# A change to a kernel

A Trainium2 kernel in Tile. Each change is traced through the code before it is run; then its result is given, and at the end why.

## The inputs

From the reference program:

~~~python
D_MODEL = 1024
BATCH = 1
SEQ = 256
DEPTH = 1
N_MOD = 6
EPS = 1e-6
GM_CHUNK = 128
GM_HEAD = 128
GM_GROUPS = D_MODEL // GM_HEAD
GM_WIDTH = GM_GROUPS * GM_HEAD
SSM_INNER = 2 * D_MODEL
SSM_HEAD_DIM = 64
SSM_HEADS = SSM_INNER // SSM_HEAD_DIM
SSM_GROUPS = 8
SSM_STATE = 128
SSM_CONV = 4
SSM_CHUNK = 128
CONV_DIM = SSM_INNER + 2 * SSM_GROUPS * SSM_STATE
D_FF = 4 * D_MODEL
IN_SIZES = (GM_WIDTH, GM_WIDTH, SSM_INNER, CONV_DIM, SSM_HEADS, D_MODEL, D_MODEL)
IN_WIDTH = sum(IN_SIZES)
MOBA_HEAD_DIM = 64
MOBA_HEADS = (D_MODEL // 2) // MOBA_HEAD_DIM
MOBA_WIDTH = MOBA_HEADS * MOBA_HEAD_DIM
MOBA_BLOCK = 256
MOBA_TOPK = 3
Q_BLOCK = 128
GLA_HEADS = 4
GLA_VAL_DIM = (D_MODEL // 2) // GLA_HEADS
GLA_KEY_DIM = GLA_VAL_DIM // 2
GLA_VWIDTH = GLA_HEADS * GLA_VAL_DIM
GLA_KWIDTH = GLA_HEADS * GLA_KEY_DIM
GLA_GATE_RANK = 16
GLA_GATE_TAU = 16.0
GLA_CHUNK = 64
MIX_WIDTH = MOBA_WIDTH + GLA_VWIDTH
D_FF_2 = 256 * ((8 * D_MODEL // 3 + 255) // 256)
CONV_WIDTH = 3
def setup_inputs(seed=0):
    out = dict(first_inputs(seed))
    for name, value in second_inputs(seed + 1).items():
        if name != "x":
            out[name + "_2"] = value
    return out
def setup_inputs(seed=0):
    import zlib
    import numpy as np
    out = dict(_drawn_inputs(seed))
    spreads = {}
    factors = {'gm_norm_w': 8.0,
     'gm_bs': 3.605,
     'conv_b': 8.0,
     'd_skip': 5.008,
     'ssm_norm_w': 4.883,
     'attn_norm_g_2': 3.033,
     'b_gate_2': 2.853,
     'gla_norm_g_2': 6.55,
     'ffn_norm_g_2': 3.97,
     'conv_b_2': 4.075,
     'final_norm_g_2': 2.848}
    for name, (base, spread) in spreads.items():
        noise = np.random.default_rng([zlib.crc32(name.encode()), seed]).standard_normal(out[name].shape)
        drawn = base * np.exp(spread * noise) if base else spread * noise
        out[name] = jnp.asarray(drawn.astype(out[name].dtype))
    for name, factor in factors.items():
        out[name] = (out[name] * factor).astype(out[name].dtype)
    return out
~~~

## The kernel

This version passes the check below. Parts that the changes do not touch are left out, as marked.

~~~python
import math
from contextlib import ExitStack, contextmanager, nullcontext
import numpy as np
import concourse.bass as bass
import concourse.tile as tile
from concourse import mybir
F32 = mybir.dt.float32
F32R = mybir.dt.float32r
I32 = mybir.dt.int32
AF = mybir.ActivationFunctionType
OP = mybir.AluOpType
PSUM = bass.MemoryType.PSUM
DRAM = bass.MemoryType.DRAM
P = 128
D = 1024
S = 256
KT = 8
EPS = 1e-6
NFF2 = 2816
NUP = NFF2 // P
NT = 43
SEQ2 = [("gq", 0), ("gk", 0), ("gv", 0), ("gv", 1), ("mq", 0), ("mk", 0), ("mv", 0), ("gr", 0), ("gr", 1),
        ("mq", 1), ("mk", 1), ("mv", 1)]
TASKS = {0: "G", 1: "H", 2: "L", 5: "0", 6: "1a4", 7: "2bA5X", 8: "3Bw6", 9: "7xY", 10: "f", 11: "cd", 12: "C", 13: "Dy", 14: "z"}
AHEAD = 1
LATER = 150
LOADS = [4, "x", 0, "c", 5, 1, 6, 2, 7, 3, "w"]
LSPLIT = 11
WSAT = 0
DT1 = 5
DT2 = 6
PF = 2
POOLS = {4: "wh", 0: "wl"}
ENG = {4: 'P', 0: 'V', 5: 'P', 1: 'A', 6: 'P', 2: 'V', 7: 'A', 3: 'P'}
RATE = [1]
RB, RW, RO, RF = 1, 1, 1, 1
LAG = 1
LAGY = 1
LAGZ = 2
LAGN = 1
G2 = 400
LOG1P = [0.9999999946562916, -0.4999989264806046, 0.3332971049886665, -0.24951616262445953,
         0.19663274255283572, -0.15269667069304194, 0.1054362378740889, -0.05637361275499006,
         0.019542527222566802, -0.0031760570101515666]
COLS = [("c", 8), ("bmod", 48), ("dtb", 1), ("alog", 1), ("convw", 128), ("convb", 32), ("dsk", 16),
        ("snw", 16), ("gnw", 8), ("fnw", 8), ("ag", 8), ("glag", 4), ("ffg", 8), ("convw2", 132),
        ("convb2", 44), ("fng", 8)]
COL = {}
_o = 0
for _n, _w in COLS:
    COL[_n] = (_o, _w)
    _o += _w
NCOL = _o
CST = {"ident": (0, 128), "tri": (128, 384)}
# ... lines 55 to 72 left out
    mm = np.concatenate([low, np.zeros((P, P), np.float32), low], 1)
    f = lambda *a: np.ascontiguousarray(np.concatenate(a, 1), dtype=np.float32)
    return f(ident, tri), f(rot, cos, sin, mm)
def level_masks():
    s = np.arange(P)[:, None] % 32
    t = np.arange(32)[None, :]
    out = []
    for lev in range(5):
        b = 2 << lev
        out.append(((s // b == t // b) & (s % b < b // 2) & (t % b >= b // 2)).astype(np.float32))
    out.append((s == t).astype(np.float32))
    return np.ascontiguousarray(np.stack(out, 1).reshape(P, 6 * 32))
def in_order():
    u0, v0, z0, x0 = 0, 1024, 2048, 4096
    b0, c0, ga0, gb0 = x0 + 2048, x0 + 3072, x0 + 4096 + 32, x0 + 4096 + 32 + 1024
    r = lambda o, n=256: list(range(o, o + n))
    seq = [("v", i, r(v0 + 256 * i)) for i in range(4)] + [("u", i, r(u0 + 256 * i)) for i in range(4)]
    rest = [("ga", i, r(ga0 + 256 * i)) for i in range(4)] + [("gb", i, r(gb0 + 256 * i)) for i in range(4)]
    for g in range(8):
        seq.append(("bc", g, r(b0 + 128 * g, 128) + r(c0 + 128 * g, 128)))
        seq.append(rest.pop(0))
        seq.append(("xs", g, r(x0 + 256 * g)))
        seq.append(("z", g, r(z0 + 256 * g)))
    return seq
def in2_order():
    r = lambda o, n=256: list(range(o, o + n))
    o = {"mq": 0, "mk": 512, "mv": 1024, "gq": 1536, "gk": 1792, "gv": 2048, "gr": 2560}
    return [(a, i, r(o[a] + 256 * i)) for a, i in SEQ2]
def up_order():
    r = lambda o, n=128: list(range(o, o + n))
    return [("up", i, r(128 * i) + r(NFF2 + 128 * i)) for i in range(NUP)]
def pack_inputs(inp):
    f = np.float32
    g = {k: np.asarray(v) for k, v in inp.items()}
    def chunk(w, rows, cols):
        c0 = cols[0]
        b = w[rows[0]:rows[1]]
        if cols[-1] - c0 == len(cols) - 1:
            b = b[:, c0:c0 + len(cols)]
        else:
            h = len(cols) // 2
            b = np.concatenate([b[:, c0:c0 + h], b[:, cols[h]:cols[h] + h]], 1)
        k = (rows[1] - rows[0]) // P
        return b.reshape(k, P, len(cols)).transpose(1, 0, 2).reshape(P, k * len(cols))
    def blocks(w, groups, width=D):
        out = []
        for c in range(width // 256):
            for a, b in groups:
                out.append(chunk(w, (a * P, b * P), range(256 * c, 256 * c + 256)))
        return np.ascontiguousarray(np.stack(out), dtype=f)
    o = {}
    o["x"] = np.ascontiguousarray(g["x"][0].T.reshape(KT, P, S).transpose(1, 0, 2).reshape(P, KT * S))
    cols = np.zeros((P, NCOL), f)
    def put(name, v, n=None):
        a, w = COL[name]
        v = np.asarray(v).reshape(-1, P).T if v.size % P == 0 else v.reshape(-1, 1)
        cols[:v.shape[0], a:a + w] = v
    put("c", g["c"])
    put("bmod", g["b_mod"])
    put("dtb", g["dt_bias"])
    put("alog", g["a_log"])
    put("convw", g["conv_w"])
    put("convb", g["conv_b"])
    put("dsk", np.repeat(g["d_skip"].reshape(-1), 64))
    put("snw", g["ssm_norm_w"])
    put("gnw", g["gm_norm_w"])
# ... lines 139 to 145 left out
    o["cols"] = cols
    o["cst"], o["cst2"] = constants()
    o["glm"] = level_masks()
    o["ws"] = np.ascontiguousarray(g["gm_ws"][0].transpose(2, 0, 1).reshape(P, 8 * P))
    o["bs"] = np.ascontiguousarray(g["gm_bs"].reshape(1, 1024))
    o["bgate"] = np.ascontiguousarray(g["b_gate_2"].reshape(1, 256))
    o["wgu"] = np.ascontiguousarray(g["w_gate_up_2"][0])
    o["wmod"] = blocks(g["w_mod"][0], [(0, 8)], 6 * D)
    w = g["w_in"][0]
# ... lines 155 to 157 left out
    o["win"] = np.stack([chunk(w, (0, D), c) for _, _, c in in_order()])
    o["wa"] = blocks(g["w_branch_gm"][0], [(0, 8)])
    o["wb"] = blocks(g["w_branch_ssm"][0], [(0, 8), (8, 16)])
    o["wo"] = blocks(g["w_out"][0], [(0, 8)])
# ... lines 162 to 175 left out
def body(ctx, tc, A, out, dbg=None):
    nc = tc.nc
    V, T, PL, SC = nc.vector, nc.tensor, nc.gpsimd, nc.scalar
    MT = PL
    cp = ctx.enter_context(tc.tile_pool(name="cp", bufs=1))
    wp = ctx.enter_context(tc.tile_pool(name="wp", bufs=3))
    tp = ctx.enter_context(tc.tile_pool(name="tp", bufs=NT))
    sp = ctx.enter_context(tc.tile_pool(name="sp", bufs=2))
    pm = ctx.enter_context(tc.tile_pool(name="pm", bufs=4, space=PSUM))
    px = ctx.enter_context(tc.tile_pool(name="px", bufs=4, space=PSUM))
    dp = ctx.enter_context(tc.tile_pool(name="dp", bufs=1, space=DRAM))
    def dump(name, ap):
        if dbg is not None:
            dbg(nc, name, ap)
    @contextmanager
    def later(n):
        p = tc.cur_priority
        tc.cur_priority = p + n
        yield
        tc.cur_priority = p
    def big(dt=F32, name="t"):
        return tp.tile([P, 2, S], dt, name=name, tag="t", bufs=NT)
    def s1(dt=F32, name="s1"):
        return sp.tile([P, S], dt, name=name, tag="s1", bufs=6)
    def s2(dt=F32, name="s2"):
        return sp.tile([P, 2, S], dt, name=name, tag="s2", bufs=4)
    def acc2():
        return pm.tile([P, 2, S], F32, name="acc", tag="acc", bufs=4)
    def aux():
        return px.tile([P, 512], F32, name="aux", tag="aux", bufs=4)
    class Res:
        def __init__(self, name):
            self.t = [big(name=name) for _ in range(4)]
        def __getitem__(self, k):
            return self.t[k // 2][:, k % 2]
    class HL:
        def __init__(self, n, name):
            self.h = [big(F32R, name + "h") for _ in range((n + 1) // 2)]
            self.l = [big(F32R, name + "l") for _ in range((n + 1) // 2)]
        def hi(self, k):
            return self.h[k // 2][:, k % 2]
        def lo(self, k):
            return self.l[k // 2][:, k % 2]
    def split(dst, k, src, eng=None):
        SC.activation(dst.hi(k), src, AF.Copy)
        (eng or V).tensor_tensor(dst.lo(k), src, dst.hi(k), op=OP.subtract)
    def split2(dst, i, src, eng=None):
        SC.activation(dst.h[i], src, AF.Copy)
        (eng or V).tensor_tensor(dst.l[i], src, dst.h[i], op=OP.subtract)
    cols = cp.tile([P, NCOL], F32, name="cols")
    nc.sync.dma_start(cols[:, :56], A["cols"][:, :56])
    xT = Res("xT")
    def col(name, i=0, n=1):
        a, w = COL[name]
        return cols[:, a + i:a + i + n]
    def load(name, i, nk=KT, m=256):
        raw = wp.tile([P, KT, 256], F32, name="raw", tag="raw", bufs=3)
        nc.sync.dma_start(raw[:, :nk, :m], A[name][i].rearrange("p (k m) -> p k m", k=nk))
        return raw
# ... lines 235 to 243 left out
    def weights(name, i, nk=KT, m=256):
        prefetch(AHEAD + 1)
        o, parts = ahead.pop(0)
        assert o == (name, i, nk, m)
        return parts
    def prefetch(n):
        while order and len(ahead) < n:
            o = order.pop(0)
            ahead.append((o, fetch(*o)))
    def fetch(name, i, nk, m):
        raw = load(name, i, nk, m)
        hk = nk // 2
        parts = []
        for a in (0, hk):
            wh = wp.tile([P, 4, 256], F32R, name="wh", tag="wh", bufs=5)[:, :hk, :m]
            wl = wp.tile([P, 4, 256], F32R, name="wl", tag="wl", bufs=5)[:, :hk, :m]
            SC.activation(wh, raw[:, a:a + hk, :m], AF.Copy)
            V.tensor_tensor(wl, raw[:, a:a + hk, :m], wh, op=OP.subtract)
            parts += [(wh[:, k], wl[:, k]) for k in range(hk)]
        return parts
    class Bank:
        def __init__(self):
            self.last = self.key = None
        def mm(self, key, out, a, b, stop=False):
            if self.last is None:
                m = T.matmul(out, a, b, start=True, stop=stop)
            elif key != self.key:
                with tc.issue_after(self.last):
                    m = T.matmul(out, a, b, start=True, stop=stop)
            else:
                m = T.matmul(out, a, b, start=False, stop=stop)
            self.key, self.last = key, m.ins
    def mm(ps, w, x, m=2):
        bank = Bank()
        for j in range(m):
            for k in range(KT):
                a, b = (t[:, j * P:j * P + P] for t in w[k])
                bank.mm(j, ps[:, j], a, x.hi(k))
                bank.mm(j, ps[:, j], a, x.lo(k))
                bank.mm(j, ps[:, j], b, x.hi(k), stop=k == KT - 1)
# ... lines 284 to 296 left out
    def mm_tok(ps, w, x):
        bank = Bank()
        for t in range(2):
            for k in range(KT):
                a, b = w[k]
                h, l = x.hi(k)[:, t * P:t * P + P], x.lo(k)[:, t * P:t * P + P]
                bank.mm(t, ps[:, t], h, a)
                bank.mm(t, ps[:, t], h, b)
                bank.mm(t, ps[:, t], l, a, stop=k == KT - 1)
    MAGIC = 0x5F3759DF
    RK = -27.0 / 1024.0
    def rsqrt(ps, n, eps, name):
        x = sp.tile([P, 16], F32, name=name + "x", tag="q0")[:, :n]
        w = sp.tile([P, 16], F32, name=name + "w", tag="q1")[:, :n]
        y = sp.tile([P, 16], F32, name=name + "y", tag="q2")[:, :n]
        t = sp.tile([P, 16], F32, name=name + "t", tag="q3")[:, :n]
        if eps is None:
            x = ps
        else:
            V.tensor_scalar(x, ps, eps, None, op0=OP.add)
        V.tensor_scalar(y.bitcast(I32), x.bitcast(I32), -0.5, MAGIC, op0=OP.mult, op1=OP.add)
        def square(y):
            if n <= 2:
                for c in range(n):
                    V.scalar_tensor_tensor(t[:, c:c + 1], y[:, c:c + 1], y[:, c:c + 1], x[:, c:c + 1],
                                           op0=OP.mult, op1=OP.mult)
            else:
                V.tensor_tensor(t, y, y, op=OP.mult)
                V.tensor_tensor(t, t, x, op=OP.mult)
        square(y)
        V.scalar_tensor_tensor(t, t, -10.0 / 3.0, t, op0=OP.add, op1=OP.mult)
        V.scalar_tensor_tensor(w, t, 5.0, y, op0=OP.add, op1=OP.mult)
        square(w)
        V.scalar_tensor_tensor(w, t, -64.0 / 3.0, w, op0=OP.add, op1=OP.mult)
        return w
    def rows(r0, r1, dst, idk=None):
        for t, r in enumerate((r0, r1)):
            T.matmul(dst[:, t * P:t * P + P], r.to_broadcast([P, P]), identk if idk is None else idk,
                     start=True, stop=True)
    class Stat:
        def __init__(self, ps, n=KT):
            self.s = sp.tile([P, S], F32, name="stat", tag="stat", bufs=2)
            self.ps, self.n, self.i = ps, n, 0
        def add(self, x, scale=1.0, eng=None):
            self.i += 1
            if self.i == 1:
                SC.activation(self.s, x, AF.Square, scale=scale)
                return
            q = s1()
            SC.activation(q, x, AF.Square, scale=scale)
            if self.i < self.n:
                (eng or V).tensor_tensor(self.s, self.s, q, op=OP.add)
                return
            bank = Bank()
            for t in range(2):
                out = self.ps[:, t:t + 1]
                bank.mm(t, out, ones[:1], epsc[:1])
                bank.mm(t, out, self.s[:, t * P:t * P + P], oneD)
                bank.mm(t, out, q[:, t * P:t * P + P], oneD, stop=True)
    cst = cp.tile([P, 512], F32, name="cst")
    def con(name):
        a, w = (CST if name in CST else CST2)[name]
        return (cst if name in CST else cst2)[:, a:a + w]
    ident = con("ident")
    tri = con("tri")
    ones = cp.tile([P, P], F32, name="ones")
    V.memset(ones, 1.0)
    oneD = cp.tile([P, 1], F32, name="oneD")
    V.memset(oneD, 1.0 / D)
    oneG = cp.tile([P, 1], F32, name="oneG")
    V.memset(oneG, 1.0 / 256)
    epsc = cp.tile([P, 1], F32, name="epsc")
    V.memset(epsc, EPS)
    identk = cp.tile([P, P], F32, name="identk")
    oneV = cp.tile([P, 1], F32, name="oneV")
    V.memset(oneV, 1.0 / 128)
    cs = cp.tile([P, KT], F32, name="cs")
    t8 = cp.tile([P, KT], F32, name="t8")
    SC.activation(t8, col("c", 0, 8), AF.Tanh, scale=0.5)
    V.scalar_tensor_tensor(t8, t8, 1.0, col("c", 0, 8), op0=OP.add, op1=OP.mult)
    V.tensor_scalar(cs, t8, 0.5, None, op0=OP.mult)
    mod = cp.tile([P, 48], F32, name="mod")
    def mod_load(i, pool=None):
        if pool:
            t = [wp.tile([P, 4, 256], F32, name="wm", tag=pool, bufs=5) for _ in range(2)]
            t = [a[:, q:q + 2] for a in t for q in (0, 2)]
        else:
            t = [big(name="wm") for _ in range(4)]
        for q in range(4):
            nc.sync.dma_start(t[q].rearrange("p k m -> p (k m)"), A["wmod"][i][:, 512 * q:512 * q + 512])
        return t
    def mod_pe(i, raw=None):
        raw = raw or mod_load(i)
        ps = aux()
        bank = Bank()
        for j in range(2):
            for k in range(KT):
                bank.mm(j, ps[:, j * P:j * P + P], raw[k // 2][:, k % 2, j * P:j * P + P],
                        cs[:, k:k + 1].to_broadcast([P, P]), stop=k == KT - 1)
        m = mod[:, 2 * i:2 * i + 2]
        V.tensor_tensor(m, ps.rearrange("p (j n) -> p j n", n=P)[:, :2, 0], col("bmod", 2 * i, 2), op=OP.add)
        V.tensor_scalar(modp[:, 2 * i:2 * i + 2], m, 1.0, None, op0=OP.add)
    def mod_ew(i, eng, raw):
        a = sp.tile([P, 256], F32, name="moda", tag="moda", bufs=4)
        if eng is V:
            b = raw[0][:, 1]
            V.tensor_scalar(a, raw[0][:, 0], cs[:, 0:1], None, op0=OP.mult)
            V.tensor_scalar(b, b, cs[:, 1:2], None, op0=OP.mult)
            for k in range(2, KT):
                c = b if k % 2 else a
                V.scalar_tensor_tensor(c, raw[k // 2][:, k % 2], cs[:, k:k + 1], c, op0=OP.mult, op1=OP.add)
            V.tensor_tensor(a, a, b, op=OP.add)
        else:
            for k in range(KT):
                SC.activation(raw[k // 2][:, k % 2], raw[k // 2][:, k % 2], AF.Copy, scale=cs[:, k:k + 1])
            PL.tensor_tensor(raw[0], raw[0], raw[1], op=OP.add)
            PL.tensor_tensor(raw[2], raw[2], raw[3], op=OP.add)
            PL.tensor_tensor(raw[0], raw[0], raw[2], op=OP.add)
            PL.tensor_tensor(a, raw[0][:, 0], raw[0][:, 1], op=OP.add)
        return i, a
    def mod_sum(i, a):
        ps = aux()
        for j in range(2):
            T.matmul(ps[:, j:j + 1], a[:, j * P:j * P + P], ones[:, :1], start=True, stop=True)
        m = mod[:, 2 * i:2 * i + 2]
        V.tensor_tensor(m, ps[:, :2], col("bmod", 2 * i, 2), op=OP.add)
        V.tensor_scalar(modp[:, 2 * i:2 * i + 2], m, 1.0, None, op0=OP.add)
    modp = cp.tile([P, 48], F32, name="modp")
    sums = []
    def row_r(ps):
        r = rsqrt(ps[:, :2], 2, None, "rr")
        pb = aux()
        rows(r[:, 0:1], r[:, 1:2], pb)
        return pb[:, :S]
    def norm_tile(h, k, x, rb, sc, sh):
        t = s1()
        V.scalar_tensor_tensor(t, x[k], modp[:, sc * 8 + k:sc * 8 + k + 1], rb, op0=OP.mult, op1=OP.mult)
        b = mod[:, sh * 8 + k:sh * 8 + k + 1]
        SC.activation(h.hi(k), t, AF.Identity, bias=b)
        V.scalar_tensor_tensor(h.lo(k), t, b, h.hi(k), op0=OP.add, op1=OP.subtract)
    raws = {}
    def first_loads(todo):
        for i in todo:
            if i == "x":
                for q in range(4):
                    nc.sync.dma_start(xT.t[q].rearrange("p k s -> p (k s)"), A["x"][:, 512 * q:512 * q + 512])
            elif i == "c":
                nc.sync.dma_start(cst, A["cst"])
                nc.sync.dma_start(cols[:, 56:], A["cols"][:, 56:])
            elif i == "w":
                prefetch(PF)
            else:
                raws[i] = mod_load(i, POOLS.get(i))
    first_loads(LOADS[:LSPLIT])
    V.tensor_scalar(identk, ident, RK, None, op0=OP.mult)
    h = HL(KT, "h")
    sums = []
    rb1 = cp.tile([P, S], F32, name="rb1", tag="rbk")
    for p in range(4):
        for i in (4 + p, p):
            if ENG[i] == "P":
                mod_pe(i, raws[i])
            else:
                sums.append(mod_ew(i, V if ENG[i] == "V" else PL, raws[i]))
        if p == 0:
            st = Stat(aux())
            for k in range(KT):
                st.add(xT[k])
            SC.activation(rb1, row_r(st.ps), AF.Copy)
            first_loads(LOADS[LSPLIT:])
        for t in sums:
            mod_sum(*t)
        sums = []
        for k in (2 * p, 2 * p + 1):
            norm_tile(h, k, xT, rb1, 1, 0)
    cwh = cp.tile([P, 160], F32, name="cwh")
    V.tensor_scalar(cwh, cols[:, COL["convw"][0]:COL["convw"][0] + 160], 0.5, None, op0=OP.mult)
    def log1p_exp(e, q):
        V.tensor_scalar(q, e, LOG1P[9], None, op0=OP.mult)
        for i in range(8, -1, -1):
            V.scalar_tensor_tensor(q, q, LOG1P[i], e, op0=OP.add, op1=OP.mult)
    NH = 32
    wdt = weights("wdt", 0, m=P)
    ps = acc2()
    mm(ps, wdt, h, m=1)
    dx = s1(name="dx")[:NH]
    V.tensor_scalar(dx, ps[:NH, 0], col("dtb")[:NH], None, op0=OP.add)
    de = s1(name="de")[:NH]
    SC.activation(de, dx, AF.Abs)
    SC.activation(de, de, AF.Exp, scale=-1.0)
# ... lines 487 to 489 left out
    V.scalar_tensor_tensor(dtT, dx, 0.0, dq, op0=OP.max, op1=OP.add)
    an = cp.tile([P, 1], F32, name="an")
# ... lines 492 to 495 left out
    dtok = cp.tile([P, 2, NH], F32, name="dtok")
    atok = cp.tile([P, 2, NH], F32, name="atok")
    ctok = cp.tile([P, 2, NH], F32, name="ctok")
    cd = dp.tile([NH, S], F32, name="cd")
    def dt_turn():
        for src, dst in ((dtT, dtok), (aT, atok)):
            pt = aux()
            for t in range(2):
                T.transpose(pt[:, t * NH:t * NH + NH], src[:, t * P:t * P + P], ident[:NH, :NH])
            V.tensor_copy(dst.rearrange("p t h -> p (t h)"), pt[:, :2 * NH])
    def dt_sums():
        pc = aux()
        bank = Bank()
# ... lines 509 to 524 left out
    vsum = cp.tile([P, 2, 4], F32, name="vsum")
    B_, C_, CB, xsT, xdt, yg, r_half = {}, {}, {}, {}, {}, {}, {}
    msum = cp.tile([P, 4, S], F32, name="msum", tag="late3")
    def conv_silu(ps, f, dst):
        a = s1(name="cv")
        SC.activation(a, ps, AF.Identity, scale=cwh[:, 96 + f:97 + f], bias=cwh[:, 128 + f:129 + f])
        for s in range(1, 4):
            j = 3 - s
            V.scalar_tensor_tensor(a[:, s:], ps[:, :S - s], cwh[:, 32 * j + f:32 * j + f + 1], a[:, s:],
                                   op0=OP.mult, op1=OP.add)
        t = s1(name="ct")
        SC.activation(t, a, AF.Tanh)
        V.scalar_tensor_tensor(dst, t, 1.0, a, op0=OP.add, op1=OP.mult)
    def sgu_v():
        V.tensor_reduce(vs2, vsum, axis=mybir.AxisListType.X, op=OP.add)
        V.tensor_scalar(vs2, vs2, 1.0 / D, None, op0=OP.mult)
        r = rsqrt(vs2, 2, EPS, "rv")
        for t in range(2):
            for i in range(4):
                V.tensor_scalar(vg[i][:, t], vg[i][:, t], r[:, t:t + 1], RK, op0=OP.mult, op1=OP.mult)
    vs2 = cp.tile([P, 2], F32, name="vs2")
    dec_tiles = {}
    def decay(g):
        for hp in range(2):
            h0 = 4 * g + 2 * hp
            cb = sp.tile([P, 2, S], F32, name="cumb", tag="s2", bufs=4)
            SC.dma_start(cb, bass.AP(tensor=cd.tensor, offset=cd.offset + h0 * S, ap=[[0, P], [S, 2], [1, S]]))
            de = sp.tile([P, 2, 384], F32, name="dec", tag="w4", bufs=2)
# ... lines 553 to 561 left out
    def cb_of(g):
        B, C = B_[g], C_[g]
        ps = aux()
        T.matmul(ps[:, :S], B[:, :P], C, start=True, stop=True)
        T.matmul(ps[:, S:384], B[:, P:], C[:, P:], start=True, stop=True)
        CB[g] = sp.tile([P, 384], F32, name="cbm", tag="w15", bufs=4)
        V.tensor_tensor(CB[g], ps[:, :384], tri, op=OP.mult)
    def xdt_of(g):
        ps = aux()
        for t in range(2):
            for f in range(2):
                T.transpose(ps[:, t * S + f * P:t * S + f * P + P], xsT[g][:, f, t * P:t * P + P], ident)
        xdt[g] = big(name="xdt")
        V.tensor_tensor(xdt[g].rearrange("p t (h q) -> p t h q", h=4),
                        ps.rearrange("p (t h q) -> p t h q", t=2, h=4),
                        dtok[:, :, 4 * g:4 * g + 4].unsqueeze(3).to_broadcast([P, 2, 4, 64]), op=OP.mult)
    def y_of(g):
        ps = aux().rearrange("p (f s) -> p f s", f=2)
# ... lines 580 to 588 left out
            V.scalar_tensor_tensor(y[:, f], xsT[g][:, f], col("dsk", 2 * g + f), ps[:, f],
                                   op0=OP.mult, op1=OP.add)
    def ssm_norm(half):
        ps = aux()
# ... lines 593 to 605 left out
    waiting = []
    def defer(lag, f, *a):
        waiting.append((n + lag, f, a))
    def run(upto):
        for t in [t for t in waiting if t[0] <= upto]:
            waiting.remove(t)
            t[1](*t[2])
    def sgu(i, ug):
        for j in range(2):
            f = 2 * i + j
# ... lines 616 to 625 left out
    def gated(i, zt):
        V.tensor_tensor(yg[i], yg[i], zt, op=OP.mult)
        q = s2(name="q")
        SC.activation(q, yg[i], AF.Square)
        PL.tensor_tensor(msum[:, i % 4], q[:, 0], q[:, 1], op=OP.add)
        if i % 4 == 3:
            defer(LAGN, ssm_norm, i // 4)
    def mod_steps(chunks):
        todo = [(i, q) for i in chunks for q in range(4)]
        tiles = []
        done = None
        while todo or tiles:
            while todo and len(tiles) < 2:
                i, q = todo.pop(0)
                t = big(name="wm")
                nc.sync.dma_start(t.rearrange("p k m -> p (k m)"), A["wmod"][i][:, 512 * q:512 * q + 512])
                tiles.append((i, q, t))
            i, q, t = tiles.pop(0)
            for k in range(2):
                SC.activation(t[:, k], t[:, k], AF.Copy, scale=cs[:, 2 * q + k:2 * q + k + 1])
            if q == 0:
                total = t
            else:
                PL.tensor_tensor(total, total, t, op=OP.add)
            if q == 2 and done is not None:
                mod_sum(*done)
            if q == 3:
                a = sp.tile([P, 256], F32, name="moda", tag="moda", bufs=4)
                PL.tensor_tensor(a, total[:, 0], total[:, 1], op=OP.add)
                done = i, a
            yield
        mod_sum(*done)
    back = mod_steps(range(8, 22))
    def mod_back(n):
        with later(LATER):
            for _ in range(n):
                next(back, None)
    vg = [None] * 4
    for n, (kind, i, _) in enumerate(in_order()):
        w = weights("win", n)
        ps = acc2()
# ... lines 667 to 670 left out
        if kind == "v":
            vg[i] = big(name="vg")
            SC.activation(vg[i], ps, AF.Gelu_apprx_tanh)
            for t in range(2):
                q = s1()
                SC.activation(q, vg[i][:, t], AF.Square, accum_out=vsum[:, t, i:i + 1])
            if i == 3:
                sgu_v()
        elif kind == "u":
            ug = big(name="ug")
            gelu = SC.activation(ug, ps, AF.Gelu_apprx_tanh).ins
            defer(LAG, sgu, i, ug)
        elif kind in ("ga", "gb"):
            gate[kind][i] = big(name=kind)
            SC.activation(gate[kind][i], ps, AF.Tanh, scale=0.5)
        elif kind == "bc":
            bt = big(name="bc")
            B_[i], C_[i] = bt[:, 0], bt[:, 1]
            conv_silu(ps[:, 0], 16 + i, B_[i])
            conv_silu(ps[:, 1], 24 + i, C_[i])
            defer(LAG, cb_of, i)
            defer(LAG, decay, i)
        elif kind == "xs":
            xsT[i] = big(name="xsT")
            for f in range(2):
                conv_silu(ps[:, f], 2 * i + f, xsT[i][:, f])
            defer(LAG, xdt_of, i)
            defer(LAGY, y_of, i)
        elif kind == "z":
            zt = s2(name="zt")
            SC.activation(zt, ps, AF.Tanh, scale=0.5)
            V.scalar_tensor_tensor(zt, zt, 1.0, ps, op0=OP.add, op1=OP.mult)
            defer(LAGZ, gated, i, zt)
# ... lines 704 to 708 left out
        if kind == "v" and i == WSAT:
            ws = cp.tile([P, 8, P], F32, name="ws", tag="late")
            nc.sync.dma_start(ws, A["ws"].rearrange("p (g i) -> p g i", g=8))
            V.tensor_tensor(ws, ws, tri[:, None, :P].to_broadcast([P, 8, P]), op=OP.mult)
            bsb = cp.tile([P, 8, P], F32, name="bsb", tag="late2")
            nc.sync.dma_start(bsb.rearrange("p g i -> p (g i)"),
                         bass.AP(tensor=A["bs"].tensor, offset=A["bs"].offset, ap=[[0, P], [1, 1024]]))
        mod_back(RATE[n] if n < len(RATE) else RATE[-1])
    for n in range(40, 46):
        run(n)
    for c in range(4):
        ps = acc2()
        mm(ps, weights("wa", c), ya)
        V.scalar_tensor_tensor(gate["ga"][c], gate["ga"][c], 1.0, ps, op0=OP.add, op1=OP.mult)
        mod_back(RB)
    mx = HL(KT, "mx")
    for c in range(4):
        ps = [acc2()[:, 0], acc2()[:, 0]]
# ... lines 727 to 731 left out
        split2(mx, c, m)
        mod_back(RW)
        dump(f"mx{c}", m.rearrange("p f s -> p (f s)"))
    with later(G2):
        mod_pe(22)
        mod_pe(23)
    g1h = cp.tile([P, 8], F32, name="g1h")
    V.tensor_scalar(g1h, mod[:, 16:24], 0.5, None, op0=OP.mult)
    x1 = Res("x1")
    st = Stat(aux())
    for c in range(4):
        ps = acc2()
# ... lines 744 to 750 left out
    rb = row_r(st.ps)
# ... lines 752 to 756 left out
        ps = acc2()
# ... lines 758 to 761 left out
        V.tensor_tensor(q, r, r, op=OP.mult)
# ... lines 763 to 765 left out
    fag = cp.tile([P, 8], F32, name="fag")
    V.tensor_tensor(fag, col("fnw", 0, 8), col("ag", 0, 8), op=OP.mult)
    def scaled(h, k, x, g):
        SC.activation(h.hi(k), x, AF.Copy, scale=g)
        V.scalar_tensor_tensor(h.lo(k), x, g, h.hi(k), op0=OP.mult, op1=OP.subtract)
    xn = HL(KT, "xn")
    st, stf = Stat(aux()), Stat(aux())
    for c in range(4):
        ps = [acc2()[:, 0], acc2()[:, 0]]
# ... lines 775 to 783 left out
    m2 = sp.tile([P, 2], F32, name="m2", tag="m2")
    V.tensor_tensor(m2, r1, r1, op=OP.mult)
    f2 = sp.tile([P, 2], F32, name="f2", tag="f2")
    V.tensor_scalar(f2, stf.ps[:, :2], EPS, RK * RK, op0=OP.subtract, op1=OP.mult)
    V.tensor_tensor(m2, m2, f2, op=OP.mult)
    r2 = rsqrt(m2, 2, EPS, "r2")
    r12 = cp.tile([P, 2], F32, name="r12")
    V.tensor_tensor(r12, r1, r2, op=OP.mult)
    V.tensor_scalar(r12, r12, RK, None, op0=OP.mult)
# ... lines 793 to 795 left out
    V.tensor_scalar(r12, r12, RK, None, op0=OP.mult)
    rb = cp.tile([P, 2, S], F32, name="rb2", tag="rbk")
# ... lines 798 to 800 left out
    def xf_tiles(a):
        for k in range(a, a + 4):
            V.scalar_tensor_tensor(xf[k], x2[k], col("fnw", k), rb[:, 1], op0=OP.mult, op1=OP.mult)
            dump(f"xf{k}", xf[k])
    glm = cp.tile([P, 6, 32], F32, name="glm")
# ... lines 806 to 810 left out
    ats = cp.tile([P, 4, 2, P], F32, name="ats", tag="late")
    PL.memset(ats, 0.0)
    cst2 = cp.tile([P, 1024], F32, name="cst2", tag="late2")
# ... lines 814 to 817 left out
    SC.dma_start(bgb, bass.AP(tensor=A["bgate"].tensor, offset=A["bgate"].offset, ap=[[0, P], [1, S]]))
    glh = cp.tile([P, 4], F32, name="glh")
    V.tensor_scalar(glh, col("glag", 0, 4), 0.5, None, op0=OP.mult)
    ps = acc2()
# ... lines 822 to 825 left out
    X = [None] * 7
# ... lines 827 to 849 left out
    G = big(name="G")
# ... lines 851 to 858 left out
        SC.activation(ge, ge, AF.Exp, scale=-1.0)
        gl = s2(name="gl")
        SC.activation(gl, ge, AF.Ln, bias=ones[:, :1])
        V.scalar_tensor_tensor(gl, gx, 0.0, gl, op0=OP.min, op1=OP.subtract)
        gls.append(gl)
    gls = []
    def gla_sums():
        gl = gls[0]
        pg = aux().rearrange("p (f t) -> p f t", f=2)
        for f in range(2):
            for t in range(2):
                T.matmul(pg[:, f, t * P:t * P + P], gl[:, t, f * P:f * P + P], tri[:, :P], start=True, stop=True)
        SC.activation(G, pg, AF.Copy, scale=1.0 / 16.0)
        dump("G", G.rearrange("p f s -> p (f s)"))
    og = [None] * 4
    osum = cp.tile([P, 4, S], F32, name="osum", tag="late3")
    def gla_head(hd):
        f, o = hd // 2, 64 * (hd % 2)
        at = ats[:, hd]
        ps = aux()[:, :384].rearrange("p (c l t) -> p c l t", c=2, l=6)
# ... lines 879 to 885 left out
        m = sp.tile([P, 2, 6, 32], F32, name="gm", tag="w15", bufs=4)
        V.tensor_tensor(m, ps, glm[:, None].to_broadcast([P, 2, 6, 32]), op=OP.mult)
        d = sp.tile([P, 2, 32], F32, name="gd", tag="gd", bufs=2)
# ... lines 889 to 892 left out
        ps = aux()
# ... lines 894 to 902 left out
        x = sp.tile([P, P], F32, name="ax", tag="ax", bufs=3)
# ... lines 904 to 910 left out
        f, at, x = hd // 2, ats[:, hd], heads[hd]
# ... lines 912 to 914 left out
        bank = Bank()
# ... lines 916 to 923 left out
        ps = aux()
# ... lines 925 to 940 left out
    def rope(q, dst, E):
        pr = aux().rearrange("p (f s) -> p f s", f=2)
        for f in range(2):
            T.matmul(pr[:, f], con("rot"), q[:, f], start=True, stop=True)
        V.tensor_tensor(dst, pr, sinb, op=OP.mult)
        PL.tensor_tensor(q, q, cosb, op=OP.mult)
        E.tensor_tensor(dst, dst, q, op=OP.add)
    scs, pts = {}, {}
    def moba_scores(i, f):
        sc = scs[i, f] = sp.tile([P, 2, 384], F32, name="sc", tag="w4", bufs=2)
# ... lines 951 to 956 left out
        mx8 = sp.tile([P, 2, 2], F32, name="mx8", tag="mx8")
# ... lines 958 to 960 left out
        sm8 = sp.tile([P, 2, 2], F32, name="sm8", tag="sm8")
# ... lines 962 to 968 left out
    def moba_turn(i, f):
        for hh in range(2):
            pt = aux()
            for j in range(3):
                T.transpose(pt[:, j * P:j * P + P], scs[i, f][:, hh, j * P:j * P + P], ident)
            p = pts[i, f, hh] = sp.tile([P, 384], F32, name="pT", tag="w15", bufs=4)
            SC.activation(p, pt[:, :384], AF.Copy)
    def moba_values(i, f):
        py = aux()
        for hh in range(2):
            o, p = 64 * hh, pts[i, f, hh]
            T.matmul(py[o:o + 64, :S], mv[i][:, 0, P * f + o:P * f + o + 64], p[:, :S], start=True, stop=False)
            T.matmul(py[o:o + 64, P:S], mv[i][:, 1, P * f + o:P * f + o + 64], p[:, S:], start=False, stop=True)
        k = 2 * i + f
        SC.activation(y2.hi(k), py[:, :S], AF.Copy)
        V.tensor_tensor(y2.lo(k), py[:, :S], y2.hi(k), op=OP.subtract)
# ... lines 985 to 994 left out
    def run2(n):
        for q in TASKS.get(n, ""):
            tasks[q]()
    soon = []
    for n, (kind, i, _) in enumerate(in2_order()):
        w = weights("win2", n)
        todo, soon = soon, []
        ps = acc2()
# ... lines 1003 to 1016 left out
        elif kind in ("mq", "mk"):
# ... lines 1018 to 1033 left out
    st = Stat(aux())
# ... lines 1035 to 1050 left out
        ps = pss[c]
# ... lines 1052 to 1057 left out
    rb3 = cp.tile([P, S], F32, name="rb3", tag="rbk")
    SC.activation(rb3, row_r(st.ps), AF.Copy)
    ac = HL(NUP, "ac")
    def conv3(ps, f):
        a = s1(name="c3")
        SC.activation(a, ps, AF.Identity, scale=col("convw2", 88 + f), bias=col("convb2", f))
        for s in range(1, 3):
            j = 2 - s
            V.scalar_tensor_tensor(a[:, s:], ps[:, :S - s], col("convw2", 44 * j + f), a[:, s:],
                                   op0=OP.mult, op1=OP.add)
        return a
    for i in range(NUP):
        ps = acc2()
# ... lines 1071 to 1077 left out
        PL.tensor_tensor(t, t, b, op=OP.mult)
        split(ac, i, t, PL)
    x4 = Res("x4")
    st = Stat(aux())
    for c in range(4):
        ps = [acc2()[:, 0], acc2()[:, 0]]
        mm_deep(ps, [("wd8", 2 * c, 8), ("wd8", 2 * c + 1, 8), ("wd6", c, 6)], ac)
        for j in range(2):
            k = 2 * c + j
            V.tensor_tensor(x4[k], ps[j], x3[k], op=OP.add)
            st.add(x4[k], eng=PL)
            SC.activation(x4[k], x4[k], AF.Copy, scale=col("fng", k))
    rb = s1(name="rb4")
    SC.activation(rb, row_r(st.ps), AF.Copy)
    for k in range(KT):
        (PL if k in (2, 5) else V).tensor_tensor(x4[k], x4[k], rb, op=OP.mult)
        if k % 2:
            nc.sync.dma_start(out[:, (k - 1) * S:(k + 1) * S], x4.t[k // 2].rearrange("p k s -> p (k s)"))
def kernel(**inputs):
    import concourse.bacc as _bacc
    from concourse.bass_utils import run_bass_kernel_spmd as _run
    arrays = pack_inputs(inputs)
    nc = _bacc.Bacc("TRN2", target_bir_lowering=False, num_devices=1)
    A = {n: nc.dram_tensor(f"in_{n}_dram", a.shape, F32, kind="ExternalInput").ap() for n, a in arrays.items()}
    out = nc.dram_tensor("out_0_dram", (P, KT * S), F32, kind="ExternalOutput").ap()
    with tile.TileContext(nc) as tc, ExitStack() as ctx:
        body(ctx, tc, A, out)
    r = _run(nc, [{f"in_{n}_dram": a for n, a in arrays.items()}], core_ids=[0])
    got = r.results[0]["out_0_dram"]
    return np.ascontiguousarray(got.reshape(P, KT, S).transpose(2, 1, 0).reshape(1, S, D))
~~~

## The check

Each version is built for the chip and then run in the instruction-level simulator with its race detector on. The run must end, and the outputs must be finite and agree with the reference within bounds. A version can fail by a data race, a semaphore race, a deadlock, NaN or inf, wrong values, a read of memory that it has not written, or a refusal by the build. The simulator fills memory that was never written with NaN and refuses most reads of bytes that still belong to an earlier tile. Tile gives a tile its slot at its first write; tiles of one tag take their slots in the order in which the code first writes them, while other ready work may be reordered; a deadlock over slots is found when the kernel is built.

## Change 1, to the kernel above

~~~diff
--- before.py
+++ after.py
@@ -18,31 +18,33 @@
 EPS = 1e-6
 NFF2 = 2816
 NUP = NFF2 // P
-NT = 43
+NT = 37
 SEQ2 = [("gq", 0), ("gk", 0), ("gv", 0), ("gv", 1), ("mq", 0), ("mk", 0), ("mv", 0), ("gr", 0), ("gr", 1),
         ("mq", 1), ("mk", 1), ("mv", 1)]
 TASKS = {0: "G", 1: "H", 2: "L", 5: "0", 6: "1a4", 7: "2bA5X", 8: "3Bw6", 9: "7xY", 10: "f", 11: "cd", 12: "C", 13: "Dy", 14: "z"}
 AHEAD = 1
 LATER = 150
-LOADS = [4, "x", 0, "c", 5, 1, 6, 2, 7, 3, "w"]
-LSPLIT = 11
+XAT = 2
+PF = 2
+ENG = "VVVVVVVVVVVVVVVV"
 WSAT = 0
 DT1 = 5
 DT2 = 6
-PF = 2
-POOLS = {4: "wh", 0: "wl"}
-ENG = {4: 'P', 0: 'V', 5: 'P', 1: 'A', 6: 'P', 2: 'V', 7: 'A', 3: 'P'}
+LAGU = 2
+LAGC = 1
+LAGX = 1
 RATE = [1]
+ONV = range(40, 48)
 RB, RW, RO, RF = 1, 1, 1, 1
 LAG = 1
 LAGY = 1
 LAGZ = 2
-LAGN = 1
+LAGN = 2
 G2 = 400
 LOG1P = [0.9999999946562916, -0.4999989264806046, 0.3332971049886665, -0.24951616262445953,
          0.19663274255283572, -0.15269667069304194, 0.1054362378740889, -0.05637361275499006,
          0.019542527222566802, -0.0031760570101515666]
-COLS = [("c", 8), ("bmod", 48), ("dtb", 1), ("alog", 1), ("convw", 128), ("convb", 32), ("dsk", 16),
+COLS = [("bmod", 48), ("dtb", 1), ("alog", 1), ("convw", 128), ("convb", 32), ("dsk", 16),
         ("snw", 16), ("gnw", 8), ("fnw", 8), ("ag", 8), ("glag", 4), ("ffg", 8), ("convw2", 132),
         ("convb2", 44), ("fng", 8)]
 COL = {}
@@ -127,7 +129,6 @@
         a, w = COL[name]
         v = np.asarray(v).reshape(-1, P).T if v.size % P == 0 else v.reshape(-1, 1)
         cols[:v.shape[0], a:a + w] = v
-    put("c", g["c"])
     put("bmod", g["b_mod"])
     put("dtb", g["dt_bias"])
     put("alog", g["a_log"])
@@ -150,7 +151,8 @@
     o["bs"] = np.ascontiguousarray(g["gm_bs"].reshape(1, 1024))
     o["bgate"] = np.ascontiguousarray(g["b_gate_2"].reshape(1, 256))
     o["wgu"] = np.ascontiguousarray(g["w_gate_up_2"][0])
-    o["wmod"] = blocks(g["w_mod"][0], [(0, 8)], 6 * D)
+    o["crow"] = np.ascontiguousarray(g["c"].reshape(1, D))
+    o["wmod"] = np.ascontiguousarray(g["w_mod"][0].T.reshape(48, P, D))
     w = g["w_in"][0]
     pad = np.zeros((D, P), f)
     pad[:, :32] = w[:, 8192:8224]
@@ -223,7 +225,9 @@
         SC.activation(dst.h[i], src, AF.Copy)
         (eng or V).tensor_tensor(dst.l[i], src, dst.h[i], op=OP.subtract)
     cols = cp.tile([P, NCOL], F32, name="cols")
-    nc.sync.dma_start(cols[:, :56], A["cols"][:, :56])
+    crow = cp.tile([1, D], F32, name="crow", tag="late3")
+    nc.sync.dma_start(crow, A["crow"])
+    nc.sync.dma_start(cols[:, :48], A["cols"][:, :48])
     xT = Res("xT")
     def col(name, i=0, n=1):
         a, w = COL[name]
@@ -337,6 +341,9 @@
         def __init__(self, ps, n=KT):
             self.s = sp.tile([P, S], F32, name="stat", tag="stat", bufs=2)
             self.ps, self.n, self.i = ps, n, 0
+        def columns(self, x, stop=False):
+            for t in range(2):
+                T.matmul(self.ps[:, t:t + 1], x[:, t * P:t * P + P], oneD, start=False, stop=stop and t == 1)
         def add(self, x, scale=1.0, eng=None):
             self.i += 1
             if self.i == 1:
@@ -344,15 +351,13 @@
                 return
             q = s1()
             SC.activation(q, x, AF.Square, scale=scale)
-            if self.i < self.n:
+            if self.i < self.n - 1:
                 (eng or V).tensor_tensor(self.s, self.s, q, op=OP.add)
                 return
-            bank = Bank()
-            for t in range(2):
-                out = self.ps[:, t:t + 1]
-                bank.mm(t, out, ones[:1], epsc[:1])
-                bank.mm(t, out, self.s[:, t * P:t * P + P], oneD)
-                bank.mm(t, out, q[:, t * P:t * P + P], oneD, stop=True)
+            if self.i < self.n:
+                T.matmul(self.ps[:, :2], ones[:1], epsc[:1], start=True, stop=False)
+                self.columns(self.s)
+            self.columns(q, self.i == self.n)
     cst = cp.tile([P, 512], F32, name="cst")
     def con(name):
         a, w = (CST if name in CST else CST2)[name]
@@ -365,64 +370,29 @@
     V.memset(oneD, 1.0 / D)
     oneG = cp.tile([P, 1], F32, name="oneG")
     V.memset(oneG, 1.0 / 256)
-    epsc = cp.tile([P, 1], F32, name="epsc")
+    epsc = cp.tile([P, 2], F32, name="epsc")
     V.memset(epsc, EPS)
     identk = cp.tile([P, P], F32, name="identk")
     oneV = cp.tile([P, 1], F32, name="oneV")
     V.memset(oneV, 1.0 / 128)
-    cs = cp.tile([P, KT], F32, name="cs")
-    t8 = cp.tile([P, KT], F32, name="t8")
-    SC.activation(t8, col("c", 0, 8), AF.Tanh, scale=0.5)
-    V.scalar_tensor_tensor(t8, t8, 1.0, col("c", 0, 8), op0=OP.add, op1=OP.mult)
-    V.tensor_scalar(cs, t8, 0.5, None, op0=OP.mult)
+    cs = cp.tile([P, D], F32, name="cs")
     mod = cp.tile([P, 48], F32, name="mod")
-    def mod_load(i, pool=None):
-        if pool:
-            t = [wp.tile([P, 4, 256], F32, name="wm", tag=pool, bufs=5) for _ in range(2)]
-            t = [a[:, q:q + 2] for a in t for q in (0, 2)]
-        else:
-            t = [big(name="wm") for _ in range(4)]
-        for q in range(4):
-            nc.sync.dma_start(t[q].rearrange("p k m -> p (k m)"), A["wmod"][i][:, 512 * q:512 * q + 512])
-        return t
-    def mod_pe(i, raw=None):
-        raw = raw or mod_load(i)
+    for a in (8, 32):
+        V.tensor_scalar(col("bmod", a, 8), col("bmod", a, 8), 1.0, None, op0=OP.add)
+    for q in range(2):
         ps = aux()
-        bank = Bank()
-        for j in range(2):
-            for k in range(KT):
-                bank.mm(j, ps[:, j * P:j * P + P], raw[k // 2][:, k % 2, j * P:j * P + P],
-                        cs[:, k:k + 1].to_broadcast([P, P]), stop=k == KT - 1)
-        m = mod[:, 2 * i:2 * i + 2]
-        V.tensor_tensor(m, ps.rearrange("p (j n) -> p j n", n=P)[:, :2, 0], col("bmod", 2 * i, 2), op=OP.add)
-        V.tensor_scalar(modp[:, 2 * i:2 * i + 2], m, 1.0, None, op0=OP.add)
-    def mod_ew(i, eng, raw):
-        a = sp.tile([P, 256], F32, name="moda", tag="moda", bufs=4)
+        T.matmul(ps, ones[:1], crow[:, 512 * q:512 * q + 512], start=True, stop=True)
+        c = cs[:, 512 * q:512 * q + 512]
+        SC.activation(c, ps, AF.Tanh, scale=0.5)
+        V.scalar_tensor_tensor(c, c, 1.0, ps, op0=OP.add, op1=OP.mult)
+    def mod_block(b, w, eng):
         if eng is V:
-            b = raw[0][:, 1]
-            V.tensor_scalar(a, raw[0][:, 0], cs[:, 0:1], None, op0=OP.mult)
-            V.tensor_scalar(b, b, cs[:, 1:2], None, op0=OP.mult)
-            for k in range(2, KT):
-                c = b if k % 2 else a
-                V.scalar_tensor_tensor(c, raw[k // 2][:, k % 2], cs[:, k:k + 1], c, op0=OP.mult, op1=OP.add)
-            V.tensor_tensor(a, a, b, op=OP.add)
-        else:
-            for k in range(KT):
-                SC.activation(raw[k // 2][:, k % 2], raw[k // 2][:, k % 2], AF.Copy, scale=cs[:, k:k + 1])
-            PL.tensor_tensor(raw[0], raw[0], raw[1], op=OP.add)
-            PL.tensor_tensor(raw[2], raw[2], raw[3], op=OP.add)
-            PL.tensor_tensor(raw[0], raw[0], raw[2], op=OP.add)
-            PL.tensor_tensor(a, raw[0][:, 0], raw[0][:, 1], op=OP.add)
-        return i, a
-    def mod_sum(i, a):
-        ps = aux()
-        for j in range(2):
-            T.matmul(ps[:, j:j + 1], a[:, j * P:j * P + P], ones[:, :1], start=True, stop=True)
-        m = mod[:, 2 * i:2 * i + 2]
-        V.tensor_tensor(m, ps[:, :2], col("bmod", 2 * i, 2), op=OP.add)
-        V.tensor_scalar(modp[:, 2 * i:2 * i + 2], m, 1.0, None, op0=OP.add)
-    modp = cp.tile([P, 48], F32, name="modp")
-    sums = []
+            V.tensor_tensor_reduce(w, w, cs, 0.5, col("bmod", b), OP.mult, OP.add, mod[:, b:b + 1])
+            return
+        PL.tensor_tensor(w, w, cs, op=OP.mult)
+        m = sp.tile([P, 1], F32, name="msum", tag="modm", bufs=4)
+        SC.activation(w, w, AF.Copy, scale=0.5, accum_out=m)
+        PL.tensor_tensor(mod[:, b:b + 1], m, col("bmod", b), op=OP.add)
     def row_r(ps):
         r = rsqrt(ps[:, :2], 2, None, "rr")
         pb = aux()
@@ -430,45 +400,42 @@
         return pb[:, :S]
     def norm_tile(h, k, x, rb, sc, sh):
         t = s1()
-        V.scalar_tensor_tensor(t, x[k], modp[:, sc * 8 + k:sc * 8 + k + 1], rb, op0=OP.mult, op1=OP.mult)
+        V.scalar_tensor_tensor(t, x[k], mod[:, sc * 8 + k:sc * 8 + k + 1], rb, op0=OP.mult, op1=OP.mult)
         b = mod[:, sh * 8 + k:sh * 8 + k + 1]
         SC.activation(h.hi(k), t, AF.Identity, bias=b)
         V.scalar_tensor_tensor(h.lo(k), t, b, h.hi(k), op0=OP.add, op1=OP.subtract)
+    slots = [None] * 16
+    for i in range(3):
+        t = wp.tile([P, KT, 256], F32, name="wm", tag="raw", bufs=3).rearrange("p k m -> p (k m)")
+        slots[2 * i], slots[2 * i + 1] = t[:, :D], t[:, D:]
+    for i in range(10):
+        slots[6 + i] = wp.tile([P, 4, 256], F32, name="wm", tag="wh" if i % 2 else "wl",
+                               bufs=5).rearrange("p k m -> p (k m)")
+    first = [k + a for k in range(KT) for a in (8, 0)]
     raws = {}
-    def first_loads(todo):
-        for i in todo:
-            if i == "x":
-                for q in range(4):
-                    nc.sync.dma_start(xT.t[q].rearrange("p k s -> p (k s)"), A["x"][:, 512 * q:512 * q + 512])
-            elif i == "c":
-                nc.sync.dma_start(cst, A["cst"])
-                nc.sync.dma_start(cols[:, 56:], A["cols"][:, 56:])
-            elif i == "w":
-                prefetch(PF)
-            else:
-                raws[i] = mod_load(i, POOLS.get(i))
-    first_loads(LOADS[:LSPLIT])
+    def first_loads(a, b):
+        for i in range(a, b):
+            nc.sync.dma_start(slots[i], A["wmod"][first[i]])
+            raws[first[i]] = slots[i]
+    first_loads(0, XAT)
+    for q in range(4):
+        nc.sync.dma_start(xT.t[q].rearrange("p k s -> p (k s)"), A["x"][:, 512 * q:512 * q + 512])
+    nc.sync.dma_start(cst, A["cst"])
+    first_loads(XAT, 16)
+    nc.sync.dma_start(cols[:, 48:], A["cols"][:, 48:])
+    prefetch(PF)
     V.tensor_scalar(identk, ident, RK, None, op0=OP.mult)
     h = HL(KT, "h")
-    sums = []
     rb1 = cp.tile([P, S], F32, name="rb1", tag="rbk")
-    for p in range(4):
-        for i in (4 + p, p):
-            if ENG[i] == "P":
-                mod_pe(i, raws[i])
-            else:
-                sums.append(mod_ew(i, V if ENG[i] == "V" else PL, raws[i]))
-        if p == 0:
+    for k in range(KT):
+        for i in range(2):
+            mod_block(first[2 * k + i], raws[first[2 * k + i]], V if ENG[2 * k + i] == "V" else PL)
+        if k == 0:
             st = Stat(aux())
-            for k in range(KT):
-                st.add(xT[k])
+            for q in range(KT):
+                st.add(xT[q])
             SC.activation(rb1, row_r(st.ps), AF.Copy)
-            first_loads(LOADS[LSPLIT:])
-        for t in sums:
-            mod_sum(*t)
-        sums = []
-        for k in (2 * p, 2 * p + 1):
-            norm_tile(h, k, xT, rb1, 1, 0)
+        norm_tile(h, k, xT, rb1, 1, 0)
     cwh = cp.tile([P, 160], F32, name="cwh")
     V.tensor_scalar(cwh, cols[:, COL["convw"][0]:COL["convw"][0] + 160], 0.5, None, op0=OP.mult)
     def log1p_exp(e, q):
@@ -630,32 +597,18 @@
         PL.tensor_tensor(msum[:, i % 4], q[:, 0], q[:, 1], op=OP.add)
         if i % 4 == 3:
             defer(LAGN, ssm_norm, i // 4)
-    def mod_steps(chunks):
-        todo = [(i, q) for i in chunks for q in range(4)]
+    def mod_steps(todo):
+        todo = list(todo)
         tiles = []
-        done = None
         while todo or tiles:
             while todo and len(tiles) < 2:
-                i, q = todo.pop(0)
-                t = big(name="wm")
-                nc.sync.dma_start(t.rearrange("p k m -> p (k m)"), A["wmod"][i][:, 512 * q:512 * q + 512])
-                tiles.append((i, q, t))
-            i, q, t = tiles.pop(0)
-            for k in range(2):
-                SC.activation(t[:, k], t[:, k], AF.Copy, scale=cs[:, 2 * q + k:2 * q + k + 1])
-            if q == 0:
-                total = t
-            else:
-                PL.tensor_tensor(total, total, t, op=OP.add)
-            if q == 2 and done is not None:
-                mod_sum(*done)
-            if q == 3:
-                a = sp.tile([P, 256], F32, name="moda", tag="moda", bufs=4)
-                PL.tensor_tensor(a, total[:, 0], total[:, 1], op=OP.add)
-                done = i, a
+                t = sp.tile([P, D], F32, name="wm", tag="wm", bufs=2)
+                nc.sync.dma_start(t, A["wmod"][todo[0]])
+                tiles.append((todo.pop(0), t))
+            b, t = tiles.pop(0)
+            mod_block(b, t, V if b in ONV else PL)
             yield
-        mod_sum(*done)
-    back = mod_steps(range(8, 22))
+    back = mod_steps(range(16, 48))
     def mod_back(n):
         with later(LATER):
             for _ in range(n):
@@ -679,7 +632,7 @@
         elif kind == "u":
             ug = big(name="ug")
             gelu = SC.activation(ug, ps, AF.Gelu_apprx_tanh).ins
-            defer(LAG, sgu, i, ug)
+            defer(LAGU, sgu, i, ug)
         elif kind in ("ga", "gb"):
             gate[kind][i] = big(name=kind)
             SC.activation(gate[kind][i], ps, AF.Tanh, scale=0.5)
@@ -688,13 +641,13 @@
             B_[i], C_[i] = bt[:, 0], bt[:, 1]
             conv_silu(ps[:, 0], 16 + i, B_[i])
             conv_silu(ps[:, 1], 24 + i, C_[i])
-            defer(LAG, cb_of, i)
-            defer(LAG, decay, i)
+            defer(LAGC, cb_of, i)
+            defer(LAGC, decay, i)
         elif kind == "xs":
             xsT[i] = big(name="xsT")
             for f in range(2):
                 conv_silu(ps[:, f], 2 * i + f, xsT[i][:, f])
-            defer(LAG, xdt_of, i)
+            defer(LAGX, xdt_of, i)
             defer(LAGY, y_of, i)
         elif kind == "z":
             zt = s2(name="zt")
@@ -732,9 +685,6 @@
         split2(mx, c, m)
         mod_back(RW)
         dump(f"mx{c}", m.rearrange("p f s -> p (f s)"))
-    with later(G2):
-        mod_pe(22)
-        mod_pe(23)
     g1h = cp.tile([P, 8], F32, name="g1h")
     V.tensor_scalar(g1h, mod[:, 16:24], 0.5, None, op0=OP.mult)
     x1 = Res("x1")
@@ -1087,12 +1037,10 @@
             V.tensor_tensor(x4[k], ps[j], x3[k], op=OP.add)
             st.add(x4[k], eng=PL)
             SC.activation(x4[k], x4[k], AF.Copy, scale=col("fng", k))
-    rb = s1(name="rb4")
-    SC.activation(rb, row_r(st.ps), AF.Copy)
-    for k in range(KT):
-        (PL if k in (2, 5) else V).tensor_tensor(x4[k], x4[k], rb, op=OP.mult)
-        if k % 2:
-            nc.sync.dma_start(out[:, (k - 1) * S:(k + 1) * S], x4.t[k // 2].rearrange("p k s -> p (k s)"))
+    rb = row_r(st.ps)[:, None, :].to_broadcast([P, 2, S])
+    for i in range(4):
+        V.tensor_tensor(x4.t[i], x4.t[i], rb, op=OP.mult)
+        nc.sync.dma_start(out[:, 2 * i * S:(2 * i + 2) * S], x4.t[i].rearrange("p k s -> p (k s)"))
 def kernel(**inputs):
     import concourse.bacc as _bacc
     from concourse.bass_utils import run_bass_kernel_spmd as _run
~~~

### Trace

1. The diff, hunk by hunk.
- Constants: `NT` 43→37 (tag "t"); `XAT`, `PF`, string `ENG`, `LAGU`, `LAGC`, `LAGX`, `ONV`; `LAGN` 1→2; "c" leaves `COLS`.
- `pack_inputs`: `crow` is [1, 1024]; `wmod` becomes [48, 128, 1024], transposed.
- `crow` tile in tag "late3"; first `cols` DMA covers 48 columns.
- `Stat`: one `start=True` matmul into `ps[:, :2]`, then `columns` with `start=False`; `epsc` is [P, 2].
- `cs` is [P, 1024], built from two "aux" banks; in-place +1 on `bmod` columns 8..15 and 32..39; `mod_block` with `tensor_tensor_reduce`, new tag "modm"; `modp`, `mod_pe`, `mod_ew`, `mod_sum` removed.
- `norm_tile` reads `mod` for the scale.
- Sixteen `slots` in tags "raw", "wh", "wl"; load order; first norm loop.
- `mod_steps`: tag "wm" in `sp`, bufs 2, blocks 16..47.
- Lags of `sgu`, `cb_of`, `decay`, `xdt_of`; `mod_pe(22)`, `mod_pe(23)` removed.
- Final scaling reads `rb` from PSUM; four output DMAs.

2. Columns. `bmod` is now (0, 48), filled by `cols[:, :48]`; the rest comes from `cols[:, 48:]`. `convw` starts at 50 and `convb` at 178, so the 160-wide `cwh` slice stays contiguous. `put("bmod")` places `b_mod[128b + p]` at partition p, column b. `w_mod.T.reshape(48, P, D)[b, p, d]` is `w_mod[d, 128b + p]`. The two indexings agree.

3. Value of `mod`. `T.matmul(ps, ones[:1], crow[...])` has K=1, M=128, N=512 and fills exactly one 2 KiB bank with c on every partition. `c = (tanh(c/2) + 1)·c` is 2·silu(c), with one PSUM input. On the `PL` path, `w·cs` is scaled by 0.5, summed into `m`, and `bmod` is added. All three operands on GpSimd are SBUF. On the `V` path the call reads as product, scale 0.5, add-reduce seeded by `col("bmod", b)`, written to `mod[:, b]`. The Trainium skill does not say what this builder's arguments are; the argument order matches the `PL` arithmetic. Is the +1 applied once? `for a in (8, 32)` covers scale blocks 1 and 4, the ones `modp` served with `sc=1` and presumably `sc=4`. It is traced before every `mod_block`, and both are on tile `cols`. Gate columns 16..23 get no +1, as before.

4. `Stat`, n=8. i=1 squares into `s`. i=2..6 add. i=7: the seed matmul writes EPS to columns 0 and 1 on 128 partitions; `columns(s)` and `columns(q)` add. i=8: `columns(q, True)` adds the last square. All eight terms arrive. Can a `start=False` matmul overwrite instead of add? The Trainium skill, "PSUM — Partial Sum Buffer", states that the first flag clears the bank's bits and sets them on the columns written, and later matmuls add where set. Both columns are set by the single seed. Each `Stat` holds its own `aux()` bank, so `st` and `stf` cannot clear one another. The seed overlaps both columns, so Tile records write-after-write edges, and the same page states that matmuls start and complete in program order. `epsc[:1]` is [1, 2], matching the output, and is fully memset.

5. First slots. `first` is [8, 0, 9, 1, ..., 15, 7]. Slots 0..5 are halves of three "raw" tiles (2048 floats each); slots 6..15 are five "wl" and five "wh" tiles of 1024 floats. All three tags are then full. `prefetch(2)` asks for "raw" tiles 4 and 5, two "wh" and two "wl" per fetch, and is traced before the `mod_block` calls that free them. Does that deadlock? The first "raw" tile frees after blocks 8 and 0. The first "wl" frees after slot 6 (block 11), the first "wh" after slot 7 (block 3), the second pair after slots 8 and 9. The releasing `mod_block` calls need only `cs`, `cols[:, :48]` and their own DMAs, all traced earlier. The waiting `SC.activation(wh, ...)` has no slot until then, and other ready work may be reordered past it. No cycle forms.

6. First norm loop. k=0 computes `mod[:, 8]` and `mod[:, 0]`; `norm_tile` reads column 8 as scale and 0 as shift. k=3 uses 11 and 3; k=7 uses 15 and 7. Each is written in the same trip. "aux" use: two `cs` banks, the `Stat` bank, `pb`: four of four. `identk` is written before `row_r`.

7. Background blocks. `range(16, 48)` is 32 steps; step j handles block 16+j. With `RATE = [1]`, one step runs per trip of the 40-trip loop, so block 47 is traced at n=31. Every later reader (`g1h`, the second norm, the last gate in 40..47) comes after the loop. Removing `mod_pe(22)` and `mod_pe(23)` loses nothing: columns 44..47 are steps 28..31. Later `mod_back` calls hit an exhausted generator and return `None`. Tag "wm": step 0 loads 16 and 17 and consumes 16; step 1 loads 18 into the slot of 16, whose readers are already traced. Two slots suffice.

8. Tag "late3". `crow` (4 KiB per partition) is read only by the two `cs` matmuls. `msum` ([P, 4, 256] floats, 4 KiB) is first written in `gated(0)` at n=13, long after. The slot size is unchanged.

9. Lags. `sgu(3)` moves to n=9. `ssm_norm(0)`: z3 is n=23, `gated(3)` runs at 25, the norm at 27. `gated(4)` (z4 at n=27) runs at 29 and rewrites `msum[:, 0]`, after the norm's trace. z7 is n=39, `gated(7)` at 41, the norm at 43, inside `range(40, 46)`. The bodies of `sgu` and `ssm_norm` are left out.

10. SBUF, per partition. Removed: six "t" slots, 12,288 bytes; "moda", 4,096 bytes; `modp`, `t8`, old `cs`, about 256. Added: `cs` 4,096; "wm" 8,192; "modm" four small padded slots. The total shrinks by about 4 KiB.

11. Is NT=37 enough? The first modulation loads, up to three background "wm" tiles of `mod_steps` and the four each of `mod_pe(22)` and `mod_pe(23)` leave tag "t"; `ug` tiles live one trip longer. At the FFN, `ac = HL(22)` holds 22 tiles, plus `x3` 4 and a split input of 8: 34. The same shape gives 16+8+4=28 for the first MLP if split whole. At the end of the main loop: `xT` 4, `h` 8, `ya` 8, gates 8 make 28, with the SSM tiles on top. Their release lines are in `y_of`, `ssm_norm` and the branch loop, left out, so that peak cannot be formed. A shortfall would appear as a build-time deadlock.

12. Final scaling. `rb` is `pb[:, :S]` broadcast to [P, 2, 256] with step 0 on the middle dim, which stays within the partition. It is the only PSUM input, and the GpSimd branch is gone, so no GpSimd access to PSUM arises. All four readers are VectorE. `rows` writes columns 0..255 before any read. The output ranges 0..511 through 1536..2047 cover `out`.

13. Weighing. No printed line yields a certain fault. The possible ones rank: slot shortage in "t" at 37, then the contract of `tensor_tensor_reduce`. The riskiest new access is the `start=False` accumulation in `columns`, opened by `T.matmul(self.ps[:, :2], ones[:1], epsc[:1], start=True, stop=False)`. The forecast is a pass.

Verdict before the run: it passes the check (chance of passing: 62 in 100).

### Result

The version deadlocked.

~~~text
DeadlockException: Deadlock detected!
Tile xnl_5984 (needed by I-6228, InstTensorScalarPtr from kernel.py::720) is waiting for a slot of tag 't' of pool 'tp' (bufs=37); all of that tag's slots are held by ffh_4902, ffh_4903, ffh_4904, ffh_4905, ffh_4906, ffh_4907, ffh_4908, ffh_4909, ffh_4910, ffh_4911, ffh_4912, ffh_4913, ffh_4914, ffh_4915, ffh_4916, ffh_4917, ffl_4918, ffl_4919, ffl_4920, ffl_4921, ffl_4922, ffl_4923, ffl_4924, ffl_4925, ffl_4926, ffl_4927, ffl_4928, ffl_4929, ffl_4930, ffl_4931, ffl_4932, ffl_4933, x1_4571, x1_4572, x1_4573, x2_5974, xnh_5980.
Tile acc_6744 (needed by I-6756, InstMatmult from kernel.py::297) is waiting for a slot of tag 'acc' (without tag= or offset=, a tile's tag is its name) of pool 'pm' (bufs=4); all of that tag's slots are held by acc_6240, acc_6241, acc_6492, acc_6493.
Tile wh_6810 (needed by I-6812, InstActivation from kernel.py::264) is waiting for a slot of tag 'wh' (without tag= or offset=, a tile's tag is its name) of pool 'wp' (bufs=5); all of that tag's slots are held by wh_6670, wh_6674, wh_6748, wh_6752, wh_6806.
Tile raw_7068 (needed by I-7069, InstDMACopy from kernel.py::237) is waiting for a slot of tag 'raw' (without tag= or offset=, a tile's tag is its name) of pool 'wp' (bufs=3); all of that tag's slots are held by raw_6804, raw_6862, raw_6920.
If the tiles on a line above must be live at the same time, raise bufs= for their tag or give some of them another tag.
  line 1051, in kernel: with tile.TileContext(nc) as tc, ExitStack() as ctx:
~~~

## Trying a fix

The first line of the message counts 16 "ffh", 16 "ffl", three "x1", one "x2" and one "xnh" tile: all 37 slots of tag "t", with "xnl_5984" waiting. Step 11 counted 16 tiles for this MLP's split input; `ff` holds 32, which likely stay until the last trip's matmuls. After the third trip 32 + 1 "x1" + 3 "x2" + 3 "xnh" + 3 "xnl" make 42, so `NT = 37` set it off. The other lines queue behind it. By step 10's arithmetic only about two slots fit back beside `cs` and tag "wm". But "wm", two tiles of 4 KiB, is idle after block 47: room for the four "xnh" halves. Tag "t" then needs 32 + 1 + 3 + 3 = 39.

~~~diff
--- before.py
+++ after.py
@@ -19,5 +19,5 @@
 NFF2 = 2816
 NUP = NFF2 // P
-NT = 37
+NT = 39
 SEQ2 = [("gq", 0), ("gk", 0), ("gv", 0), ("gv", 1), ("mq", 0), ("mk", 0), ("mv", 0), ("gr", 0), ("gr", 1),
         ("mq", 1), ("mk", 1), ("mv", 1)]
@@ -719,5 +719,8 @@
         SC.activation(h.hi(k), x, AF.Copy, scale=g)
         V.scalar_tensor_tensor(h.lo(k), x, g, h.hi(k), op0=OP.mult, op1=OP.subtract)
-    xn = HL(KT, "xn")
+    xn = HL(0, "xn")
+    xn.l = [big(F32R, "xnl") for _ in range(4)]
+    xnh = [sp.tile([P, 4, S], F32R, name="xnh", tag="wm", bufs=2) for _ in range(2)]
+    xn.h = [t[:, a:a + 2] for t in xnh for a in (0, 2)]
     st, stf = Stat(aux()), Stat(aux())
     for c in range(4):
~~~

The peak of 39 meets 39 slots exactly, and while `xn` lives, 39 plus four halves in "wm" equal the 43 slots of the passing kernel. Two more slots cost 4,096 bytes, which leaves the total about 160 bytes below the passing version. The slices are used like those of `wh`. The risks are a peak in left-out lines after `xn` dies and a second fault that the deadlock hid, such as the contract of `tensor_tensor_reduce`. A pass is likelier. Chance of passing: 76 in 100.

The patched version passed the check.

The run confirms that 39 slots, with the `xnh` halves in "wm", suffice for the check; the version was not run on a chip. The patch cures the fault. It gives up two of the six slots that the change saved, and the two hunks were not tested alone. "only about two slots fit back" says too much: step 10 compares totals, so two keep within the passing kernel's. The per-trip peak rests on left-out lines.

## Why change 1 failed

The deciding rule comes from the check's terms and the list of holders: a tile takes its slot at its first write and keeps it until its last use ends, so a tag needs as many slots as it has tiles that must be live at once.

Before the change, the 43 slots of "t" left enough room beside the first MLP's split tiles for the `x1`, `x2` and `xn` tiles.

On a chip. The build stops while the instructions are being ordered, so no program exists and nothing reaches a chip.

The trace in hindsight. Step 11 asked the right question and answered it for the first MLP with a wrong count: "The same shape gives 16+8+4=28 for the first MLP if split whole." `D_FF = 4 * D_MODEL` is 4096, or 32 blocks of 128 features. `HL` allocates `(n + 1) // 2` tiles for `h` and again for `l`, so 16+16. The step had applied that doubling correctly to `ac` (22).

With the step's own terms the total is 32+8+4 = 44, above even the old 43, which called for a recount trip by trip. The step instead sought the peak at the end of the main loop. Step 13 ranked the shortage first among possible faults yet forecast a pass. Its second doubt, `tensor_tensor_reduce`, is answered for the check by the patched version, which leaves those calls as they were and passed.

To carry over. When a change lowers `bufs` of a tag shared across the kernel, count the live tiles of that tag at every phase, with hi/lo splits counted twice and the next phase's outputs included. Removing one user of the tag lowers the peak only if that user is live at the peak.
